# A change to a kernel

A Trainium2 kernel in raw Bass. Each change is traced through the code before it is run; then its result is given, and at the end why.

## The inputs

From the reference program:

~~~python
D_MODEL = 2048
BATCH = 1
SEQ = 256
DEPTH = 1
DEC_BATCH = 8
DEC_SEQ = 4
PAST_LEN = 2048
PAGE_SIZE = 128
D_MIX = D_MODEL
D_MLSTM = D_MIX // 2
N_HEADS = 4
HEAD_DIM = D_MLSTM // N_HEADS
D_CONV = D_MIX - D_MLSTM
CONV_WIDTH = 31
D_FF = 5632
CHUNK = 64
EPS = 1e-6
FFN_RES = 0.5
D_IN = 4 * D_MLSTM + 2 * D_CONV + 2 * N_HEADS
kernel_name = "hymba_mlstm_conformerconv_macaron_step"
_drawn_inputs = setup_inputs
def setup_inputs(seed: int = 0) -> dict:
    key = jax.random.key(seed)
    ks = iter(jax.random.split(key, 40))
    nrm = lambda shape, s: jax.random.normal(next(ks), shape, jnp.float32) * s
    gain = lambda shape: 1.0 + nrm(shape, 0.05)
    Lr = DEPTH
    b_f = jnp.broadcast_to(jnp.linspace(3.0, 6.0, N_HEADS, dtype=jnp.float32), (Lr, N_HEADS)) + nrm((Lr, N_HEADS), 0.01)
    return {
        "x_prompt": nrm((BATCH, SEQ, D_MODEL), 1.0),
        "x_sample": nrm((DEC_BATCH, DEC_SEQ, D_MODEL), 1.0),
        "state_mlstm_C": nrm((Lr, DEC_BATCH, N_HEADS, HEAD_DIM, HEAD_DIM), 0.1),
        "state_mlstm_n": nrm((Lr, DEC_BATCH, N_HEADS, HEAD_DIM), 0.1),
        "state_mlstm_m": nrm((Lr, DEC_BATCH, N_HEADS), 1.0),
        "state_conv": nrm((Lr, DEC_BATCH, CONV_WIDTH - 1, D_CONV), 0.5),
        "g_ffn1_pre": gain((Lr, D_MODEL)),
        "w_ffn1_gate": nrm((Lr, D_MODEL, D_FF), D_MODEL ** -0.5),
        "w_ffn1_up": nrm((Lr, D_MODEL, D_FF), D_MODEL ** -0.5),
        "w_ffn1_down": nrm((Lr, D_FF, D_MODEL), D_FF ** -0.5),
        "g_ffn1_post": gain((Lr, D_MODEL)),
        "g_mix_pre": gain((Lr, D_MODEL)),
        "w_in": nrm((Lr, D_MODEL, D_IN), D_MODEL ** -0.5),
        "b_igate": nrm((Lr, N_HEADS), 0.1),
        "b_fgate": b_f,
        "w_dw": nrm((Lr, CONV_WIDTH, D_CONV), CONV_WIDTH ** -0.5),
        "b_dw": nrm((Lr, D_CONV), 0.02),
        "g_conv_ln": gain((Lr, D_CONV)),
        "b_conv_ln": nrm((Lr, D_CONV), 0.02),
        "w_out": nrm((Lr, D_MIX, D_MODEL), D_MIX ** -0.5),
        "g_mix_post": gain((Lr, D_MODEL)),
        "g_ffn2_pre": gain((Lr, D_MODEL)),
        "w_ffn2_gate": nrm((Lr, D_MODEL, D_FF), D_MODEL ** -0.5),
        "w_ffn2_up": nrm((Lr, D_MODEL, D_FF), D_MODEL ** -0.5),
        "w_ffn2_down": nrm((Lr, D_FF, D_MODEL), D_FF ** -0.5),
        "g_ffn2_post": gain((Lr, D_MODEL)),
    }
def setup_inputs(seed=0):
    import zlib
    import numpy as np
    out = dict(_drawn_inputs(seed))
    spreads = {}
    factors = {'b_dw': 3.473, 'b_conv_ln': 7.614, 'g_ffn2_post': 3.455}
    for name, (base, spread) in spreads.items():
        noise = np.random.default_rng([zlib.crc32(name.encode()), seed]).standard_normal(out[name].shape)
        drawn = base * np.exp(spread * noise) if base else spread * noise
        out[name] = __import__('jax').numpy.asarray(drawn.astype(out[name].dtype))
    for name, factor in factors.items():
        out[name] = (out[name] * factor).astype(out[name].dtype)
    return out
~~~

## The kernel

This version passes the check below. Parts that the changes do not touch are left out, as marked.

~~~python
from contextlib import ExitStack
import concourse.bass as bass
import concourse.mybir as mybir
import numpy as np
F32 = mybir.dt.float32
F32R = mybir.dt.float32r
ALU = mybir.AluOpType
ACT = mybir.ActivationFunctionType
AX_X = mybir.AxisListType.X
P = 128
D_MODEL = 2048
D_FF = 5632
SEQ = 256
NB, NT = 8, 4
NS = NB * NT
TOK = SEQ + NS
H, DH = 4, 256
DC = DH // P
D_MLSTM = H * DH
D_CONV = D_MODEL - D_MLSTM
TAPS = 31
# ... lines 22 to 25 left out
CH = 8
SLOTS = 4
# ... lines 28 to 31 left out
LOOK = 3
# ... lines 33 to 39 left out
LAST_BANK = 5
LATE_BANK = (7, 6, 5, 7)
BLOCKS = (0, P, TOK - P)
FIRST = 5
# ... lines 44 to 47 left out
EARLY_P, EARLY_T = FFN_PIECES, FFN_TILES
HEAD_P, HEAD_T = EARLY_P + XC // CH, EARLY_T + 1
# ... lines 50 to 64 left out
MIX = OUT_P - HEAD_P
CONV_AT = (0, 18, 42, 66)
KEYS_AT = (8, 30, 54, 78)
GATE_O_AT = (26, 50, 74, 90)
EARLY = (1, "a0")
GATE_M = 32
# ... lines 71 to 73 left out
QUERY_AT = ((16, 4), (14, 1), (14, 1), (16, 1))
ATTEND_AT = ((17, 5), (15, 5), (15, 5), (17, 5))
# ... lines 76 to 81 stand in the diff
        for n, kind in enumerate(("a0", "b0", "a1", "b1")):
            if (h, kind) != EARLY:
                kinds[CONV_AT[h] // 2 + n] = (h, kind)
        for n, kind in enumerate(("k0", "k1", "v0", "v1", "q0", "q1")):
            kinds[KEYS_AT[h] // 2 + n] = (h, kind)
        for n, kind in enumerate(("o0", "o1")):
            kinds[GATE_O_AT[h] // 2 + n] = (h, kind)
    return kinds
TILE_KINDS = tile_kinds()
def tile_of(h, kind):
    return EARLY_T if (h, kind) == EARLY else HEAD_T + TILE_KINDS.index((h, kind))
# ... lines 93 to 96 left out
def dve_splits(g, i=None):
    if HEAD_P + MIX_FROM + LOOK <= g < HEAD_P + MIX + 8:
        return g - HEAD_P - LOOK in DVE_LO
    if i is None:
        for begin, n in ((0, 0), (EARLY_P, 4), (FFN2_P, 4)):
            if n <= g - begin <= 18:
                return g - begin not in (12, 13)
    return g % 2 == 0
# ... lines 105 to 108 left out
        self.eng, self.sem, self.base, self.k, self.i, self.per = eng, sem, 0, 0, None, 0
# ... lines 110 to 114 left out
        self.base, self.k, self.i, self.per = self.base + self.k, 0, i, per
    def leave(self, times):
        assert self.k == self.per, (self.k, self.per)
        self.base, self.k, self.i, self.per = self.base + self.per * times, 0, None, 0
def hybrid_layer_kernel(nc, stream, x_in, vecs, gate_w, gate_vec, c_in, n_in, conv_in,
                        y_out, cp_out, np_out, cs_out, ns_out, m_out, conv_out):
    with ExitStack() as ctx:
        def sb(name, shape, dt=F32):
            return ctx.enter_context(nc.sbuf_tensor(name, shape, dt))
        def sem(name):
            return ctx.enter_context(nc.semaphore(name))
# ... lines 126 to 142 left out
        scr = sb("scr", [P, 7, TOK])
        arena = [-(-nc.sbuf_base // 32) * 32]
        pad_bytes = -(-4 * PADT // 32) * 32
        def place(name, shape, dt=F32, where=None):
            t = nc.alloc_sbuf_tensor_at(name, shape, dt, offset=where if where is not None else arena[0])
            if where is None:
                arena[0] += -(-4 * int(np.prod(shape[1:])) // 32) * 32
            return t
# ... lines 151 to 159 stand in the diff
        y_at = arena[0]
        y = place("y", [P, XC, TOK])
# ... lines 162 to 166 left out
        qkvo = place("qkvo", [P, 4, DC, TOK])
        yc = place("yc", [P, CC, TOK])
        c_at = arena[0]
        C = place("C", [P, NB, DC, DH])
        lfb = place("lfb", [H, PADT], F32, c_at)
        lfm = place("lfm", [H, PADT], F32, c_at + pad_bytes)
        igp = place("igp", [H, PADT], F32, c_at + 2 * pad_bytes)
        one = place("one", [H, PADT], F32, c_at + 3 * pad_bytes)
# ... lines 175 to 185 stand in the diff
        qw = place("qw", [P, DC, 2, NS])
        assert arena[0] <= y_end, (arena, y_end)
        arena[0] = y_end
        gt = place("gt", [H, 5, TOK], F32, arena[0])
        vm_at = arena[0]
        gwt_at = vm_at + 4 * 5 * TOK
# ... lines 192 to 198 stand in the diff
        prod_at = arena[0]
        prod = place("prod", [P, NT, NB, TAPS])
# ... lines 201 to 204 left out
        both = place("both", [NS + H, SEQ + P], F32, prod_at + 4 * R_GK)
# ... lines 206 to 214 left out
        turn = place("turn", [P, 2])
        sel = place("sel", [P, NS + H])
        gv = place("gv", [H, 2 + NB])
        mout = place("mout", [H, 1 + NB])
        assert arena[0] <= nc.sbuf_usable_end, (arena, nc.sbuf_usable_end)
# ... lines 220 to 235 stand in the diff
        x_landed = [sem(f"x_landed{n}") for n in range(len(X_GROUPS))]
        half_landed, half_hi, half_lo = sem("half_landed"), sem("half_hi"), sem("half_lo")
# ... lines 238 to 244 left out
        hi_ready = sem("hi_ready")
        lo_ready = [sem(f"lo_ready{s}") for s in range(SLOTS)]
# ... lines 247 to 264 left out
        hist_landed, sigb_ready, u_ready = sem("hist_landed"), sem("sigb_ready"), sem("u_ready")
        tap_chain, red_ready, prod_ready = sem("tap_chain"), sem("red_ready"), sem("prod_ready")
# ... lines 267 to 274 stand in the diff
        sc_done, st_ready, num_done, rden_ready, ro_ready = (sem("sc_done"), sem("st_ready"), sem("num_done"),
                                                             sem("rden_ready"), sem("ro_ready"))
# ... lines 277 to 291 left out
        v_turned, v_stored, v_landed = sem("v_turned"), sem("v_stored"), sem("v_landed")
        k_turned, k_stored, late_landed = sem("k_turned"), sem("k_stored"), sem("late_landed")
# ... lines 294 to 322 left out
        def _(sp):
# ... lines 324 to 337 left out
            for s in range(SLOTS):
                x_group(5 + s)
                sp.wait_ge(lo_ready[s], 1)
                sp.dma_start(raw[:, s, :], stream[SLOTS + s]).then_inc(landed[s], 16)
            sp.dma_start(vec[:, XC:VEC], vecs[:, XC:VEC]).then_inc(vec_landed, 16)
            sp.dma_start(gwt[:, :, :], gate_w).then_inc(gates_landed, 16)
            with sp.Fori(2, PIECES // SLOTS) as m:
                for s in range(SLOTS):
                    sp.wait_ge(lo_ready[s], m * 1)
                    sp.dma_start(raw[:, s, :], stream[m * SLOTS + s]).then_inc(landed[s], 16)
            for g in range(PIECES // SLOTS * SLOTS, PIECES):
                sp.wait_ge(lo_ready[g % SLOTS], g // SLOTS)
                sp.dma_start(raw[:, g % SLOTS, :], stream[g]).then_inc(landed[g % SLOTS], 16)
# ... lines 351 to 374 left out
        def _(pe):
# ... lines 376 to 380 left out
            def piece_start(g, per, i):
                pe.wait_ge(lo_ready[g % SLOTS], at(g // SLOTS + 1, per // SLOTS, i))
# ... lines 383 to 400 left out
            def project_first(T, g, x_from):
# ... lines 402 to 424 left out
                for k in range(1, XC):
                    blocks = [(t,) + divmod(FIRST * k + t, CH) for t in range(FIRST)]
                    w = [(g + n) % SLOTS for t, n, j in blocks]
                    cols = [slice(j * P, (j + 1) * P) for t, n, j in blocks]
# ... lines 429 to 451 left out
            def token_sums(src, first, last, rest=0):
                for c, lo in enumerate(BLOCKS):
                    if rest and c == 1:
                        pe.wait_ge(sq_rest, rest)
                    mm = pe.matmul(bank[4][:, c:c + 1], src[:, lo:lo + P], ones[:, 0:1],
# ... lines 457 to 459 left out
            def post_norm(stage, banks):
# ... lines 461 to 469 left out
                for b in banks:
                    for c, lo in enumerate(BLOCKS):
                        mm = pe.transpose(bank[b][:, lo:lo + P], nfac[:, c:c + 1].broadcast_to([P, P]), ident[:, :])
                    mm.then_inc(norm_row, 1)
# ... lines 474 to 518 left out
            def gate_parts():
# ... lines 520 to 523 left out
                for r in range(XC // Q_GROUP):
                    for j in range(Q_GROUP):
                        mm = pe.matmul(bank[7][GATE_M * j:GATE_M * (j + 1), 0:TOK], gwt[:, r * Q_GROUP + j, :],
                                       x[:, r * Q_GROUP + j, :], start=r == 0, stop=r == XC // Q_GROUP - 1,
                                       skip_group_check=True, tile_position=(0, GATE_M * j))
                mm.then_inc(gates_part, 1)
            def gate_sums():
                pe.wait_ge(sel_ready, 2)
                pe.wait_ge(gates_kept, 1)
                pe.matmul(bank[7][0:NS + H, 0:TOK], sel[:, :], scr[:, 4, :], start=True, stop=True).then_inc(gates_done, 1)
            def token_columns():
# ... lines 535 to 538 left out
                for t in range(3):
                    mm = pe.matmul(bank[7][:, 2 * H * t:2 * H * (t + 1)], both[:, t * P:(t + 1) * P], turn8,
                                   start=True, stop=True)
                mm.then_inc(colT_done, 1)
            def scores(h):
                pe.wait_ge(tile_evicted, tile_of(h, "q1") + 1)
                pe.wait_ge(keys4_ready, h + 1)
# ... lines 546 to 554 left out
                for c in range(DC):
                    mm = pe.matmul(bank[7][:, SEQ + P:SEQ + P + NS], keys4[:, c, :], q[:, c, SEQ:TOK],
                                   start=(c == 0), stop=(c == DC - 1))
                mm.then_inc(sc_done, 1)
            def query_memory(h):
# ... lines 560 to 564 left out
                for r in range(NB // Q_GROUP):
                    for c in range(DC):
                        for j in range(Q_GROUP):
                            mm = pe.matmul(bank[4][NS * j:NS * (j + 1), 0:DH], qw[:, c, r, :],
# ... lines 569 to 571 left out
                mm.then_inc(qc_done, 1)
            def denominators(h):
                pe.wait_ge(st_ready, h + 1)
                pe.wait_ge(sums_ready, h + 1)
                out = bank[7]
                pe.matmul(out[:, 0:P], ones[:, :], st[:, 0:P], start=True, stop=False, skip_group_check=True)
# ... lines 578 to 584 stand in the diff
                    pe.wait_ge(mix_ready, 2 * h)
# ... lines 586 to 594 stand in the diff
            def update_memory(h, b):
                if b < 2:
# ... lines 597 to 601 left out
                for c in range(DC):
                    mm = pe.matmul(out[:, c * DH:(c + 1) * DH], k4[:, c * P:(c + 1) * P], vm[:, b, :],
                                   start=True, stop=True)
                mm.then_inc(cu_done, 1)
            def prompt_memory(h):
                pe.wait_ge(late_landed, 32)
                if h == 2:
                    pe.wait_ge(rpost_ready, 3)
                if h == 3:
                    pe.wait_ge(late_copied, 1)
# ... lines 612 to 620 stand in the diff
                pe.matmul(bank[4][:, 0:TOK], ones[:, :], ysum[:, :], start=True, stop=True).then_inc(ln_sum, 1)
            def ln_squares():
# ... lines 623 to 625 left out
            def between(p, j):
                for h in range(H):
                    k = p - KEYS_AT[h]
# ... lines 629 to 723 left out
        def _(act):
            def split_hi(g, per=0, i=None):
                if g >= PIECES:
                    return
                act.wait_ge(landed[g % SLOTS], at(16 * (g // SLOTS + 1), 16 * per // SLOTS, i))
                if g >= SLOTS or i is not None:
                    act.wait_ge(piece_done, at(g - 3, per, i))
                act.activation(whi[:, g % SLOTS, :], raw[:, g % SLOTS, :], ACT.Copy).then_inc(hi_ready, 1)
# ... lines 732 to 741 left out
            def early_operands(pre, post):
                act.activation(scr[:, 0, :], x[:, 0, :], ACT.Copy, scale=gain(pre, 0)).then_inc(old_first, 1)
                act.activation(y[:, 1, :], y[:, 1, :], ACT.Copy, scale=gain(post, 1)).then_inc(y_second, 1)
            def x_operands(g, pre, stage, splits):
                n_new, n_x = (XC - 2) * stage, XC * (stage + 1)
                act.wait_ge(norm_row, 2 * stage + 2)
                act.activation(rpost[:, :], bank[5][:, 0:TOK], ACT.Copy).then_inc(rpost_ready, 1)
                for c in range(1, XC):
# ... lines 750 to 752 left out
                    if c == 1:
                        act.wait_ge(x_ready, n_x + 1)
                        act.activation(x[:, 0, :], bank[6][:, 0:TOK], ACT.Copy).then_inc(x_first, 1)
# ... lines 756 to 759 left out
                    act.activation(xh[:, c, :], x[:, c, :], ACT.Copy, scale=gain(pre, c)).then_inc(x_hi, 1)
# ... lines 761 to 764 left out
            def first_operands():
# ... lines 766 to 768 left out
                def high(c):
                    group = [a <= c < b for a, b in X_GROUPS].index(True)
                    act.wait_ge(x_landed[group], 16)
                    act.activation(xh[:, c, :], x[:, c, :], ACT.Copy, scale=gain("g_ffn1_pre", c)).then_inc(x_hi, 1)
# ... lines 773 to 775 left out
                act.activation(whi[:, 0, 0:FIRST * P], raw[:, 0, 0:FIRST * P], ACT.Copy).then_inc(first_hi, 1)
# ... lines 777 to 780 left out
                act.activation(whi[:, 0, FIRST * P:PIECE], raw[:, 0, FIRST * P:PIECE], ACT.Copy).then_inc(hi_ready, 1)
                act.wait_ge(half_landed, 16)
                act.activation(whi[:, 1, 0:HALF], raw[:, 1, 0:HALF], ACT.Copy).then_inc(half_hi, 1)
                act.wait_ge(landed[1], 16)
                act.activation(whi[:, 1, HALF:PIECE], raw[:, 1, HALF:PIECE], ACT.Copy).then_inc(hi_ready, 1)
# ... lines 786 to 794 left out
            def ffn(g, T, f_from, sq_from, norm_at):
                for half, n in enumerate(FF_HALVES):
                    def gate_up(i, T, f, k, before, after):
# ... lines 798 to 802 left out
                        act.activation(scr[:, 2, :], scr[:, f % 2, :], ACT.Sigmoid).then_inc(sig_ready, 1)
# ... lines 804 to 806 left out
                        act.activation(hh[:, k, :], scr[:, 4, :], ACT.Copy).then_inc(h_hi, 1)
# ... lines 808 to 821 left out
                    T, g = T + 2 * n, g + UP_PIECES[half]
# ... lines 823 to 830 stand in the diff
                    if half == 0:
# ... lines 832 to 838 left out
            def last_squares(src):
                act.activation(sq[:, 1, 0:P], src[:, 0:P], ACT.Square).then_inc(sq_ready, 1)
                act.activation(sq[:, 1, P:TOK], src[:, P:TOK], ACT.Square).then_inc(sq_rest, 1)
            def down_body(g, T, tiles, n, per, i, half, sq_from, d0, norm_at):
                t = 0
                for p in range(per):
                    split_hi(g + p + LOOK, per, i)
                    if (p + 1) * CH >= (t + 1) * n:
                        if half == 1:
# ... lines 848 to 852 left out
                            if c < XC - 1:
                                act.wait_ge(tile_evicted, T + t + 1)
                                src = y[:, c, :]
                            else:
                                act.wait_ge(piece_done, g + per)
                                src = bank[LAST_BANK][:, 0:TOK]
                            act.wait_ge(ssq_added, SQ_BUFS + sq_from + c - 1)
                            if c < XC - 1:
                                act.activation(sq[:, c % 2, :], src, ACT.Square).then_inc(sq_ready, 1)
# ... lines 862 to 866 left out
                            elif c == XC - 1:
                                act.activation(y[:, c, :], src, ACT.Copy).then_inc(tile_evicted, 1)
# ... lines 869 to 876 left out
            def gate_logs():
# ... lines 878 to 880 left out
                act.activation(g_e, g_az, ACT.Exp, scale=-1.0).then_inc(e_ready, 1)
# ... lines 882 to 895 left out
            def conv_part(h, c):
                if h == 0 and c == 9:
                    act.wait_ge(tile_evicted, tile_of(0, "b1") + 1)
                    act.activation(scr[:, 2:4, :], scr[:, 5:7, :], ACT.Sigmoid).then_inc(sigb_ready, 2)
                if h and c in (4, 8):
# ... lines 901 to 903 left out
                    act.activation(scr[:, 2, :], scr[:, 1, :], ACT.Sigmoid).then_inc(sigb_ready, 1)
# ... lines 905 to 907 left out
                    act.dma_start(upad[:, :, DEC_AT:UP_W], conv_in[h]).then_inc(hist_landed, 16)
# ... lines 909 to 918 stand in the diff
            def head_part(h, k):
# ... lines 920 to 930 left out
                if k == 9:
# ... lines 932 to 937 left out
                    act.activation(wt[:, 0:SEQ], bc[:, h % 2, R_BM:R_BM + SEQ], ACT.Exp, bias=col[:, 0, h:h + 1])
                    act.activation(wt[:, SEQ:SEQ + P], bc[:, h % 2, R_BM + P:R_BM + SEQ], ACT.Exp, bias=col[:, 2, h:h + 1])
                    act.wait_ge(cap_added, h + 1)
                    act.activation(wt[:, SEQ + P:SEQ + P + NS], wt[:, SEQ + P:SEQ + P + NS], ACT.Exp,
                                   bias=col[:, 4, h:h + 1]).then_inc(w_exp, 1)
                if k == 8:
                    act.wait_ge(tile_evicted, tile_of(h, "v1") + 1)
                    if h:
                        act.wait_ge(sc_done, h)
# ... lines 947 to 991 stand in the diff
                    act.wait_ge(cu_evicted, NB * (h + 1))
                    act.dma_start(cs_out[h], C[:, :, :, :]).then_inc(cs_stored, 16)
            def gate_part(h, o):
                if o in (2, 4):
# ... lines 996 to 1001 left out
                    act.activation(qkvo[:, 3, e, :], scr[:, 3, :], ACT.Sigmoid).then_inc(osig_ready, 1)
                if o in ((7, 7) if h == H - 1 else (5, 7)):
                    for e in (0, 1) if h == H - 1 else ((o - 5) // 2,):
                        act.wait_ge(hm_ready, 2 * h + e + 1)
                        act.activation(mh[:, h * DC + e, :], bank[5 + e][:, 0:TOK], ACT.Copy).then_inc(hm_hi, 1)
            def ln_part(p):
                if p == MIX - 6:
# ... lines 1009 to 1014 left out
                    act.activation(scr[:, 0, :], yc[:, 7, :], ACT.Square).then_inc(ln_sq, 1)
                if p == MIX - 3:
                    act.wait_ge(ln_var, 1)
                    act.activation(scr[:, 2, :], scr[:, 1, :], ACT.Sqrt).then_inc(ln_sd, 1)
# ... lines 1019 to 1024 left out
                if p in (MIX + 1, MIX + 2):
# ... lines 1026 to 1028 left out
                    act.activation(xh[:, 4 * n:4 * n + 4, :], yc[:, 4 * n:4 * n + 4, :], ACT.Copy).then_inc(ln_hi, 1)
            for p in range(MIX_FROM, MIX + 8):
                split_hi(HEAD_P + p + LOOK)
                if p == MIX_FROM:
                    load_table(2, ACT.Sqrt)
                    act.wait_ge(gates_part, 1)
                    act.activation(scr[:, 4, :], bank[7][:, 0:TOK], ACT.Copy).then_inc(gates_kept, 1)
# ... lines 1036 to 1074 left out
            act.activation(y[:, XC - 1, :], last, ACT.Copy).then_inc(tile_evicted, 1)
# ... lines 1076 to 1078 left out
            act.wait_ge(v_stored, 64 * H)
            act.wait_ge(k_stored, 64 * H)
# ... lines 1081 to 1089 left out
            act.activation(rpost[:, :], bank[5][:, 0:TOK], ACT.Copy).then_inc(rpost_ready, 1)
# ... lines 1091 to 1093 left out
        def _(dve):
            chain = Chain(dve, dve_chain)
            link = chain.link
            def split_lo(g, per=0, i=None):
# ... lines 1098 to 1100 left out
                dve.tensor_tensor(wlo[:, g % SLOTS, :], raw[:, g % SLOTS, :], whi[:, g % SLOTS, :].bitcast(F32),
                                  ALU.subtract).then_inc(lo_ready[g % SLOTS], 1)
# ... lines 1103 to 1196 left out
            def evict_scaled(T, tper, i, out, k=None):
                src = bank[tile_bank(T)][:, 0:TOK]
# ... lines 1199 to 1242 left out
            def down_body(g, T, tiles, n, per, i, half, d0):
                t = 0
                for p in range(per):
                    split_lo(g + p + LOOK, per, i)
                    if (p + 1) * CH >= (t + 1) * n:
# ... lines 1248 to 1254 left out
                        src = bank[(T + t - 1) % 4][:, 0:TOK]
# ... lines 1256 to 1260 left out
            def evict(p):
                h, kind = TILE_KINDS[p // 2 - 1]
                T = HEAD_T + p // 2 - 1
                j = int(kind[1])
                src = bank[tile_bank(T)][:, 0:TOK]
                dve.wait_ge(piece_done, HEAD_P + p)
# ... lines 1267 to 1277 left out
                elif kind[0] == "v":
                    if h:
                        dve.wait_ge(k_stored, 64 * h)
# ... lines 1281 to 1309 left out
            dve.wait_ge(piece_done, HEAD_P + MIX_FROM)
# ... lines 1311 to 1350 left out
            dve.tensor_reduce(ntmp[:, 0, :].rearrange("p (r j) -> p r j", j=Q_GROUP), own, AX_X, ALU.add)
            link(dve.tensor_reduce(turn[:, 1:2], cap[:, :], AX_X, ALU.max))
            dve.tensor_reduce(turn[:, 0:1], ntmp[:, 0, :], AX_X, ALU.add).then_inc(turn_ready, 1)
            dve.tensor_scalar(turn[:, 1:2], turn[:, 1:2], 0.0, None, ALU.is_ge).then_inc(turn_ready, 1)
            def tap(h, j, k):
# ... lines 1356 to 1365 left out
                                                   op0=ALU.mult, op1=ALU.add)
# ... lines 1367 to 1373 stand in the diff
                        dve.wait_ge(red_ready, n)
                    windows = bass.AP(upad, j * UP_W + DEC_AT, [[2 * UP_W, P], [1, NT], [DEC_W, NB], [1, TAPS]])
                    taps = bass.AP(vec, V_TAP + n * TAPS, [[VEC, P], [0, NT], [0, NB], [1, TAPS]])
                    dve.tensor_tensor(prod[:, :, :, :], windows, taps, ALU.mult).then_inc(prod_ready, 1)
                    dve.wait_ge(prod_ready, n + 1)
                    y_dec = yc[:, n, SEQ:TOK].rearrange("p (b t) -> p t b", t=NT)
                    dve.tensor_reduce(y_dec, prod[:, :, :, :], AX_X, ALU.add).then_inc(red_ready, 1)
# ... lines 1381 to 1399 left out
            def head_part(h, k):
                late = LATE[h] > 0
                if k == 7 and h == 0:
                    dve.wait_ge(colT_done, 1)
                    dve.tensor_copy(col[:, :, :].rearrange("p k h -> p (k h)"), bank[7][:, 0:6 * H])\
                       .then_inc(col_ready, 1)
                    dve.wait_ge(col_ready, 1)
                if k == 8:
                    if h == 0:
# ... lines 1409 to 1438 stand in the diff
                    if h:
                        dve.wait_ge(num_done, 3 * h)
                    n, groups = Q_GROUP * NT, NB // Q_GROUP
                    w = bc[:, h % 2, R_WI:R_GK].rearrange("p (r i) -> p r i", r=groups).unsqueeze(1)
                    link(dve.tensor_tensor(bass.AP(qw, 0, [[DC * groups * NS, P], [groups * NS, DC], [NS + n, groups], [1, n]]),
                                           qkvo[:, 0, :, SEQ:TOK].rearrange("p c (r i) -> p c r i", r=groups),
# ... lines 1445 to 1452 left out
                if k == 13:
                    dve.wait_ge(sc_done, h + 1)
                    dve.wait_ge(w_ready, h + 1)
                    if h:
                        dve.wait_ge(num_done, 3 * h)
                        dve.wait_ge(ro_ready, 2 * h)
                    n = SEQ + P
                    dve.tensor_tensor(st[:, 0:n], bank[7][:, 0:n], wt[:, 0:n], ALU.mult)
                    again = bank[5][:, 0:P + NS]
                    link(dve.tensor_tensor(again, bank[7][:, SEQ:n + NS], wt[:, SEQ:n + NS], ALU.mult))
                    dve.tensor_tensor(st[:, n:n + NS].rearrange("p (r j t) -> p r j t", j=Q_GROUP, t=NT),
                                      again[:, P:P + NS].rearrange("p (r j t) -> p r j t", j=Q_GROUP, t=NT),
                                      own, ALU.add).then_inc(st_ready, 1)
                    dve.tensor_tensor(scr[:, 4, P:SEQ], again[:, 0:P], st[:, P:SEQ], ALU.add)
                    dve.tensor_tensor(scr[:, 4, SEQ:TOK], again[:, P:P + NS], qwn[:, 0, :], ALU.add)\
# ... lines 1468 to 1473 stand in the diff
                if k == 14 and h < H - 1:
                    conv_decode(h)
                if k == 15:
                    dve.wait_ge(num_done, 3 * h + 1)
                    den = bank[7][:, 0:TOK]
                    link(dve.scalar_tensor_tensor(out=scr[:, 4, :], in0=den, scalar=-1.0,
                                                  in1=bc[:, h % 2, R_EM:R_EM + TOK], op0=ALU.mult, op1=ALU.max))
                    dve.tensor_tensor(scr[:, 4, :], den, scr[:, 4, :], ALU.max).then_inc(den_ready, 1)
                    dve.wait_ge(den_ready, h + 1)
                    dve.reciprocal(scr[:, 4, :], scr[:, 4, :]).then_inc(rden_ready, 1)
                first = k - 16 - LATE[h]
                for b in ((0, 1, 2), (3, 4), (5, 6, 7))[first] if 0 <= first < 3 else ():
                    dve.wait_ge(cu_done, NB * h + b + 1)
                    src = bank[4 if b % 2 else 7][:, :]
# ... lines 1488 to 1502 left out
            def gate_part(h, o):
                late = h == H - 1
                if o in ((6,) if late else (4, 6)):
                    for e in (0, 1) if late else (o // 2 - 2,):
                        dve.wait_ge(num_done, 3 * h + 3)
                        dve.wait_ge(ro_ready, 2 * h + e + 1)
                        head = bank[5 + e][:, 0:TOK]
                        dve.tensor_tensor(head, head, qkvo[:, 3, e, :], ALU.mult).then_inc(hm_ready, 1)
                if o in ((7,) if late else (6, 8)):
                    for e in (0, 1) if late else (o // 2 - 3,):
                        dve.wait_ge(hm_hi, 2 * h + e + 1)
                        dve.tensor_tensor(ml[:, h * DC + e, :], bank[5 + e][:, 0:TOK],
                                          mh[:, h * DC + e, :].bitcast(F32), ALU.subtract).then_inc(mix_ready, 1)
            def ln_part(p):
# ... lines 1517 to 1530 left out
                if p == MIX - 3:
                    dve.wait_ge(ln_sqsum, 1)
                    dve.wait_ge(sigb_ready, 2 * H)
                    dve.tensor_scalar(scr[:, 1, :], mean, 1.0 / D_CONV, EPS, ALU.mult, ALU.add).then_inc(ln_var, 1)
# ... lines 1535 to 1548 left out
                if p in (MIX + 1, MIX + 2):
                    n = p - MIX - 1
                    dve.wait_ge(ln_hi, n + 1)
                    dve.tensor_tensor(xh[:, CC + 4 * n:CC + 4 * n + 4, :], yc[:, 4 * n:4 * n + 4, :],
                                      xh[:, 4 * n:4 * n + 4, :].bitcast(F32), ALU.subtract).then_inc(conv_ready, 1)
            for p in range(MIX_FROM, MIX + 8):
# ... lines 1555 to 1558 left out
                for h in range(H):
                    head_part(h, p - KEYS_AT[h])
# ... lines 1561 to 1563 left out
                    ln_part(p)
                split_lo(HEAD_P + p + LOOK)
# ... lines 1566 to 1572 stand in the diff
                else:
                    dve.wait_ge(piece_done, OUT_P + 8)
                out_evict(t, None)
            with dve.Fori(1, XC // 4 - 1) as i:
                for p in range(8):
                    split_lo(OUT_P + p + LOOK, 8, i)
# ... lines 1579 to 1581 left out
            for p in range(8):
                split_lo(OUT_P + p + LOOK, 8, XC // 4 - 1)
# ... lines 1584 to 1595 left out
        def _(pool):
            def split_lo(g, per=0, i=None):
# ... lines 1598 to 1600 left out
                pool.tensor_tensor(wlo[:, g % SLOTS, :], raw[:, g % SLOTS, :], whi[:, g % SLOTS, :].bitcast(F32),
                                   ALU.subtract).then_inc(lo_ready[g % SLOTS], 1)
# ... lines 1603 to 1725 left out
            def head_part(h, k):
                if k == 8:
# ... lines 1728 to 1731 left out
                    pool.tensor_tensor(wt[:, SEQ + P:SEQ + P + NS], bc[:, h % 2, R_BM + SEQ:R_BM + TOK], cap[:, :], ALU.add)\
                        .then_inc(cap_added, 1)
                    pool.wait_ge(tile_evicted, tile_of(h, "k1") + 1)
                    if h:
                        pool.wait_ge(nn_ready, h)
                        pool.wait_ge(k_turned, h)
                    for c in range(DC):
                        last = pool.tensor_tensor(scr[:, 5 + c, :], qkvo[:, 1, c, :], bc[:, h % 2, R_GK:R_GK + TOK], ALU.mult)
                    last.then_inc(kg_ready, 1)
                if k == 10:
                    pool.wait_ge(w_exp, h + 1)
# ... lines 1743 to 1748 stand in the diff
                    pool.wait_ge(rden_ready, h + 1)
                    pool.wait_ge(osig_ready, 2 * h + e + 1)
                    pool.tensor_tensor(qkvo[:, 3, e, :], qkvo[:, 3, e, :], scr[:, 4, :], ALU.mult).then_inc(ro_ready, 1)
            for p in range(MIX_FROM, MIX + 8):
                split_lo(HEAD_P + p + LOOK)
# ... lines 1754 to 1759 left out
                for h in range(H):
                    conv_part(h, p - CONV_AT[h])
                    head_part(h, p - KEYS_AT[h])
# ... lines 1763 to 1787 left out
def _pieces(w, order):
    chunks = w.reshape(w.shape[0] // P, P, w.shape[1] // P, P)
    flat = np.array(order).reshape(-1, CH, 2)
# ... lines 1791 to 1806 left out
def kernel(**inputs):
# ... lines 1808 to 1813 left out
    per = D_MLSTM // P
# ... lines 1815 to 1829 left out
    col = lambda v: v.reshape(-1, P).T
# ... lines 1831 to 1863 left out
~~~

## The check

Each version is built for the chip and then run in the instruction-level simulator with its race detector on. The run must end, and the outputs must be finite and agree with the reference within bounds. A version can fail by a data race, a semaphore race, a deadlock, NaN or inf, wrong values, a read of memory that it has not written, or a refusal by the build. The simulator fills memory that was never written with NaN and refuses most reads of bytes that still belong to an earlier tile.

## Change 1, to the kernel above

~~~diff
--- before.py
+++ after.py
@@ -76,6 +76,8 @@
 MIX_FROM = (FIRST - 1) * XC // CH
 DVE_LO = {h + k for h in KEYS_AT[1:3] for k in (12, 13, 14, 20, 21)} | {h + k for h in KEYS_AT[:1] for k in (18, 20)} | {MIX + k for k in (-9, -6, -5, -4, -1, 0, 1, 2, 4)}
 Q_GROUP = 4
+VBLOCKS = DC * SEQ // NS
+DBLOCKS = 2 * DC
 def tile_kinds():
     kinds = [None] * (H * HEAD_TILES - 1)
     for h in range(H):
@@ -151,9 +153,8 @@
         xl_at = arena[0]
         xl = place("xl", [P, XC, TOK], F32R)
         row_copy = nc.dram_tensor("row_copy", [H, ROWS], F32, kind="Internal").ap()
-        turned_v = nc.dram_tensor("turned_v", [SEQ // NS, NS, DC, H, P // NS, NS], F32, kind="Internal").ap()
-        turned_d = nc.dram_tensor("turned_d", [H, NS, 2, DC, P // NS, NS], F32, kind="Internal").ap()
-        turned_k = nc.dram_tensor("turned_k", [SEQ // NS, NS, DC, H, P // NS, NS], F32, kind="Internal").ap()
+        turned_v = nc.dram_tensor("turned_v", [VBLOCKS + DBLOCKS, NS, H, P // NS, NS], F32, kind="Internal").ap()
+        turned_k = nc.dram_tensor("turned_k", [VBLOCKS, NS, H, P // NS, NS], F32, kind="Internal").ap()
         mix_at = arena[0]
         hh = place("hh", [P, FF_HALVES[0], TOK], F32R)
         hl = place("hl", [P, FF_HALVES[0], TOK], F32R)
@@ -175,11 +176,11 @@
         mrun = place("mrun", [H, PADT], F32, c_at + 4 * pad_bytes)
         cpr = place("cpr", [P, DC, DH])
         bc = place("bc", [P, 2, ROWS])
-        vtok = place("vtok", [P, 2, DH])
+        vtok = place("vtok", [P, DC, 2, P])
         k4 = place("k4", [P, DH], F32R)
         v4 = place("v4", [P, DH], F32R)
         vs = place("vs", [P, DH])
-        kraw = place("kraw", [P, DH])
+        dec = place("dec", [P, 2, DH])
         wt = place("wt", [P, SEQ + P + NS])
         st = place("st", [P, SEQ + P + NS])
         col = place("col", [P, 6, H])
@@ -192,7 +193,7 @@
         gwt = place("gwt", [P, XC, GATE_M], F32, gwt_at)
         assert gwt_at + 4 * XC * GATE_M <= vm_at + 4 * NB * DH
         vm = place("vm", [P, NB, DH], F32R)
-        late_kv = place("late_kv", [P, 2, 2, H * DH], F32, xl_at)
+        late_kv = place("late_kv", [P, 2, DC, 2, H * P], F32, xl_at)
         late_c = place("late_c", [P, H, DC, DH], F32, vm_at)
         upad_at = arena[0]
         upad = place("upad", [P, 2, UP_W])
@@ -220,16 +221,15 @@
         rowc, rowg = both[0:H, :], both[NS:NS + H, :]
         def squares(h):
             flat = prod[:, :, :, :].rearrange("p t b k -> p (t b k)") if h < H - 1 else bc[:, 0, :]
-            return flat[:, 0:DC * SEQ].rearrange("p (c s) -> p c s", c=DC)
-        def dec_squares(h):
-            flat = prod[:, :, :, :].rearrange("p t b k -> p (t b k)") if h < H - 1 else bc[:, 0, :]
-            return flat[:, DC * SEQ:DC * (SEQ + 2 * NS)].rearrange("p (n a) -> p n a", a=NS)
-        key_squares = qkvo[:, 2, :, :].rearrange("p c t -> p (c t)")[:, 0:DC * SEQ].rearrange("p (c s) -> p c s", c=DC)
+            return flat[:, 0:(VBLOCKS + DBLOCKS) * NS].rearrange("p (q a) -> p q a", a=NS)
+        key_squares = qkvo[:, 2, :, :].rearrange("p c t -> p (c t)")[:, 0:DC * SEQ].rearrange("p (q a) -> p q a", a=NS)
+        def over(blocks, n):
+            per = SEQ // NS
+            return blocks[:, per * n:per * (n + 1), :].rearrange("p q a -> p (q a)")
         ysum = rpost
         own = bass.AP(ident, 0, [[P, P], [Q_GROUP * NT, NB // Q_GROUP], [NS + NT, Q_GROUP], [1, NT]])
         qct = sq[:, :, :].rearrange("p a t -> p (a t)")[:, 0:DH]
         keys4 = cpr[:, 0, :].rearrange("p (c m) -> p c m", c=DC)
-        vraw = cpr[:, 1, :]
         psum = ctx.enter_context(nc.psum_tensor("bank", [P, 8, 512], F32))
         bank = [psum[:, i, :] for i in range(8)]
         landed = [sem(f"piece_landed{s}") for s in range(SLOTS)]
@@ -267,8 +267,7 @@
         conv_done, ysum_added = sem("conv_done"), sem("ysum_added")
         w_exp, w_ready, wz_ready, mask_ready = sem("w_exp"), sem("w_ready"), sem("wz_ready"), sem("mask_ready")
         dec_hi, dec_lo, vm_ready = sem("dec_hi"), sem("dec_lo"), sem("vm_ready")
-        keys4_ready, d_turned, d_stored, d_landed = (sem("keys4_ready"), sem("d_turned"), sem("d_stored"),
-                                                     sem("d_landed"))
+        keys4_ready, dec_landed, dec_part = sem("keys4_ready"), sem("dec_landed"), sem("dec_part")
         qw_ready, den_ready = sem("qw_ready"), sem("den_ready")
         qc_done, qc_evicted, cu_done, cu_evicted = (sem("qc_done"), sem("qc_evicted"), sem("cu_done"),
                                                     sem("cu_evicted"))
@@ -578,7 +577,7 @@
                 pe.matmul(out[:, P:TOK], ones[:, :], scr[:, 4, P:TOK], start=False, stop=True, skip_group_check=True)\
                     .then_inc(num_done, 1)
             def attend(h):
-                pe.wait_ge(v_landed, 32 * (h + 1))
+                pe.wait_ge(v_landed, 16 * (h + 1))
                 pe.wait_ge(sums_ready, h + 1)
                 pe.wait_ge(qc_evicted, h + 1)
                 if h:
@@ -586,9 +585,9 @@
                 for e in range(DC):
                     out = bank[5 + e]
                     cols = slice(e * P, (e + 1) * P)
-                    pe.matmul(out[:, 0:SEQ], vtok[:, 0, cols], st[:, 0:SEQ], start=True, stop=False,
+                    pe.matmul(out[:, 0:SEQ], vtok[:, e, 0, :], st[:, 0:SEQ], start=True, stop=False,
                               skip_group_check=True)
-                    pe.matmul(out[:, P:SEQ], vtok[:, 1, cols], st[:, SEQ:SEQ + P], start=False, stop=True,
+                    pe.matmul(out[:, P:SEQ], vtok[:, e, 1, :], st[:, SEQ:SEQ + P], start=False, stop=True,
                               skip_group_check=True)
                     pe.matmul(out[:, SEQ:TOK], qct[:, cols], st[:, SEQ + P:SEQ + P + NS], start=False, stop=True,
                               skip_group_check=True).then_inc(num_done, 1)
@@ -612,9 +611,9 @@
                 out = bank[LATE_BANK[h]]
                 for c in range(DC):
                     for t in range(2):
-                        v = late_kv[:, 0, t, :].rearrange("p (c h e) -> p c h e", c=DC, h=H)[:, :, h, :]
-                        mm = pe.matmul(out[:, c * DH:(c + 1) * DH], late_kv[:, 1, t, (c * H + h) * P:(c * H + h + 1) * P],
-                                       v, start=(t == 0), stop=(t == 1))
+                        own = slice(h * P, (h + 1) * P)
+                        mm = pe.matmul(out[:, c * DH:(c + 1) * DH], late_kv[:, 1, c, t, own], late_kv[:, 0, :, t, own],
+                                       start=(t == 0), stop=(t == 1))
                 mm.then_inc(late_done, 1)
             def ln_mean():
                 pe.wait_ge(ysum_added, 2 * H)
@@ -823,8 +822,8 @@
                     if half == 1 and norm_at == 4:
                         act.wait_ge(piece_done, g)
                         for m, a in enumerate((turned_v, turned_k)):
-                            rows_of = a.rearrange("j b c h i a -> (j b) (c h i a)").rearrange("(p t) e -> p t e", p=P)
-                            act.dma_start(late_kv[:, m, :, :], rows_of).then_inc(late_landed, 16)
+                            act.dma_start(late_kv[:, m, :, :, :].rearrange("p c t e -> p (c t) e"),
+                                          by_token(a[0:VBLOCKS]).rearrange("p n h i a -> p n (h i a)")).then_inc(late_landed, 16)
                     tiles = 4 if half == 0 else 8
                     per = tiles * n // CH
                     loops = XC // tiles
@@ -909,10 +908,11 @@
                 if c == (14 if h == 0 else 11):
                     act.wait_ge(u_ready, 2 * h + 2)
                     act.dma_start(conv_out[h], upad[:, :, SEQ:UP_W]).then_inc(conv_stored, 16)
+            def by_token(blocks):
+                return blocks.rearrange("(n j) b h i a -> (j b) n h i a", j=P // NS)
             def store_squares(a, h, src, stored):
                 for i in range(P // NS):
-                    act.dma_start(a[:, :, :, h, i, :].rearrange("j b c a -> b c j a"),
-                                  src[NS * i:NS * (i + 1), :, :].rearrange("b c (j a) -> b c j a", a=NS))\
+                    act.dma_start(a[:, :, h, i, :].rearrange("q b a -> b q a"), src[NS * i:NS * (i + 1), :, :])\
                        .then_inc(stored, 16)
             def spread_rows(h):
                 act.dma_start(bc[:, h % 2, :], row_copy[h:h + 1, :].broadcast_to([P, ROWS])).then_inc(bc_landed[h % 2], 16)
@@ -947,45 +947,38 @@
                     act.activation(keys4.rearrange("p c (j t) -> p c j t", j=P // NS), four(qkvo[:, 1, :, SEQ:TOK]),
                                    ACT.Copy).then_inc(keys4_ready, 1)
                 if k == 9:
-                    act.wait_ge(d_turned, h + 1)
-                    for i in range(P // NS):
-                        act.dma_start(turned_d[h][:, :, :, i, :].rearrange("b n c a -> b (n c) a"),
-                                      dec_squares(h)[NS * i:NS * (i + 1), :, :]).then_inc(d_stored, 16)
-                if k == 10:
                     act.wait_ge(v_turned, h + 1)
                     store_squares(turned_v, h, squares(h), v_stored)
                 if k == 11:
-                    act.wait_ge(d_stored, 64 * (h + 1))
+                    act.wait_ge(v_stored, 64 * (h + 1))
                     if h:
                         act.wait_ge(dec_lo, h)
+                        act.wait_ge(num_done, 3 * h)
                     for j in range(P // NS):
-                        for n, t in enumerate((vraw, kraw)):
-                            act.dma_start(t[NS * j:NS * (j + 1), :], turned_d[h][:, n, :, :, :].rearrange("b c i a -> b (c i a)"))\
-                               .then_inc(d_landed, 16)
-                if k == 12:
-                    act.wait_ge(v_stored, 64 * (h + 1))
-                    if h:
-                        act.wait_ge(num_done, 3 * h)
-                    for t in range(2):
-                        half = turned_v[4 * t:4 * t + 4, :, :, h, :, :].rearrange("j b c i a -> (j b) c (i a)")
-                        act.dma_start(vtok[:, t, :].rearrange("p (c e) -> p c e", c=DC), half).then_inc(v_landed, 16)
-                if k == 19:
-                    act.wait_ge(k_turned, h + 1)
-                    store_squares(turned_k, h, key_squares, k_stored)
-                if k == 12:
-                    act.wait_ge(d_landed, 128 * (h + 1))
+                        rows_of = turned_v[VBLOCKS:VBLOCKS + DBLOCKS, :, h, :, :].rearrange("q b i a -> b q (i a)")
+                        act.dma_start(dec[NS * j:NS * (j + 1), :, :].rearrange("p n (c e) -> p (n c) e", c=DC), rows_of)\
+                           .then_inc(dec_landed, 16)
+                    act.dma_start(vtok[:, :, :, :].rearrange("p c t e -> p (c t) e"),
+                                  by_token(turned_v[0:VBLOCKS])[:, :, h, :, :].rearrange("p n i a -> p n (i a)"))\
+                       .then_inc(v_landed, 16)
+                if k == 13:
+                    act.wait_ge(dec_landed, 64 * (h + 1))
                     act.wait_ge(col_ready, 1)
                     act.wait_ge(turn_ready, 2)
                     if h:
                         act.wait_ge(cu_done, NB * h)
                         act.wait_ge(qc_evicted, h)
-                    act.activation(vs[:, :], vraw, ACT.Copy, scale=turn[:, 1:2])
-                    act.activation(v4[:, :], vraw, ACT.Copy, scale=col[:, 5, h:h + 1])
-                    act.activation(k4[:, :], kraw[:, :], ACT.Copy).then_inc(dec_hi, 1)
-                if k in (13, 14):
+                    act.activation(vs[:, :], dec[:, 0, :], ACT.Copy, scale=turn[:, 1:2])
+                    act.activation(v4[:, :], dec[:, 0, :], ACT.Copy, scale=col[:, 5, h:h + 1])
+                    act.activation(k4[:, :], dec[:, 1, :], ACT.Copy).then_inc(dec_hi, 1)
+                    act.activation(dec[:, 0, :], dec[:, 0, :], ACT.Copy, scale=col[:, 5, h:h + 1]).then_inc(dec_hi, 1)
+                if k == 19:
+                    act.wait_ge(k_turned, h + 1)
+                    store_squares(turned_k, h, key_squares, k_stored)
+                if k in (14, 15):
                     act.wait_ge(dec_lo, h + 1)
                     act.wait_ge(mask_ready, 1)
-                    for b in range(4 * (k - 13), 4 * (k - 12)):
+                    for b in range(4 * (k - 14), 4 * (k - 13)):
                         act.activation(vm[:, b, :], v4[:, :].bitcast(F32), ACT.Copy, scale=mask[:, b:b + 1])\
                            .then_inc(vm_ready, 1)
                 if k == 20 + LATE[h]:
@@ -1367,7 +1360,6 @@
                 ins.then_inc(tap_chain, 1)
             def conv_decode(h):
                 dve.wait_ge(v_stored, 64 * min(h + 1, H - 1))
-                dve.wait_ge(d_stored, 64 * min(h + 1, H - 1))
                 for j in range(2):
                     n = 2 * h + j
                     if n:
@@ -1409,30 +1401,19 @@
                         dve.wait_ge(rows_stored, 32)
                     else:
                         dve.wait_ge(v_stored, 64 * h)
-                        dve.wait_ge(d_stored, 64 * h)
                     dve.wait_ge(tile_evicted, tile_of(h, "v1") + 1)
                     for c in range(DC):
-                        last = dve.transpose(out=squares(h)[:, c, :], in_=qkvo[:, 2, c, 0:SEQ])
-                    last.then_inc(v_turned, 1)
+                        dve.transpose(out=over(squares(h), c), in_=qkvo[:, 2, c, 0:SEQ])
                     for n in range(2):
                         for c in range(DC):
-                            last = dve.transpose(out=dec_squares(h)[:, DC * n + c, :], in_=qkvo[:, 2 - n, c, SEQ:TOK])
-                    last.then_inc(d_turned, 1)
+                            last = dve.transpose(out=squares(h)[:, VBLOCKS + DC * n + c, :], in_=qkvo[:, 2 - n, c, SEQ:TOK])
+                    last.then_inc(v_turned, 1)
                 if k == 18:
                     dve.wait_ge(kg_ready, h + 1)
-                    dve.wait_ge(d_turned, h + 1)
+                    dve.wait_ge(v_turned, h + 1)
                     for c in range(DC):
-                        last = dve.transpose(out=key_squares[:, c, :], in_=scr[:, 5 + c, 0:SEQ])
+                        last = dve.transpose(out=over(key_squares, c), in_=scr[:, 5 + c, 0:SEQ])
                     last.then_inc(k_turned, 1)
-                if k == 13:
-                    dve.wait_ge(dec_hi, h + 1)
-                    for r in (NS, 3 * NS):
-                        dve.scalar_tensor_tensor(out=v4[r:r + NS, :], in0=vraw[r:r + NS, :],
-                                                 scalar=col[r:r + NS, 5, h:h + 1], in1=v4[r:r + NS, :].bitcast(F32),
-                                                 op0=ALU.mult, op1=ALU.subtract)
-                    half = slice(2 * NS, P)
-                    dve.tensor_tensor(k4[half, :], kraw[half, :], k4[half, :].bitcast(F32), ALU.subtract)\
-                       .then_inc(dec_lo, 1)
                 if k == 12:
                     dve.wait_ge(tile_evicted, tile_of(h, "q1") + 1)
                     dve.wait_ge(bc_landed[h % 2], 16 * (h // 2 + 1))
@@ -1468,6 +1449,7 @@
                        .then_inc(sums_ready, 1)
                 if k == (16 if late else 15):
                     dve.wait_ge(qc_done, h + 1)
+                    dve.wait_ge(dec_hi, 2 * h + 1)
                     dve.wait_ge(turn_ready, 2)
                     dve.scalar_tensor_tensor(out=qct[:, :], in0=bank[4][:, 0:DH], scalar=turn[:, 0:1], in1=vs[:, :],
                                              op0=ALU.mult, op1=ALU.add).then_inc(qc_evicted, 1)
@@ -1566,7 +1548,6 @@
             def out_evict(t, i):
                 dve.tensor_copy(y[:, at(t, 4, i), :], bank[(OUT_T + t) % 4][:, 0:TOK]).then_inc(tile_evicted, 1)
             dve.wait_ge(v_stored, 64 * H)
-            dve.wait_ge(d_stored, 64 * H)
             for t in range(4):
                 if t < 3:
                     dve.wait_ge(out0_done, t + 1)
@@ -1743,6 +1724,21 @@
                     diag = wt[:, 0:2 * SEQ - P].rearrange("p (k l) -> p k l", l=P)[:, 0:3:2, :]
                     pool.affine_select(out=diag, in_=diag, compare_op=ALU.is_ge, fill=0.0, base=0,
                                        pattern=[[0, 2], [1, P]], channel_multiplier=-1).then_inc(w_ready, 1)
+                if k == 13:
+                    g = HEAD_P + KEYS_AT[h] + k + LOOK
+                    while dve_splits(g):
+                        g -= 1
+                    pool.wait_ge(lo_ready[g % SLOTS], g // SLOTS + 1)
+                    pool.wait_ge(w_ready, h + 1)
+                    pool.wait_ge(dec_hi, 2 * (h + 1))
+                    for n, r in enumerate((NS, 3 * NS)):
+                        pool.tensor_tensor(v4[r:r + NS, :], dec[r:r + NS, 0, :], v4[r:r + NS, :].bitcast(F32), ALU.subtract)\
+                            .then_inc(dec_part, 1)
+                        pool.wait_ge(dec_part, 2 * h + n + 1)
+                    half = slice(2 * NS, P)
+                    pool.tensor_tensor(k4[half, :], dec[half, 1, :], k4[half, :].bitcast(F32), ALU.subtract)\
+                        .then_inc(dec_lo, 1)
+                    pool.wait_ge(dec_lo, h + 1)
             def gate_part(h, o):
                 if o in (3, 5):
                     e = (o - 3) // 2
~~~

### Trace

1. Hunks in order.
 - Constants `VBLOCKS` = 2·256/32 = 16, `DBLOCKS` = 4.
 - DRAM `turned_v` becomes [20, 32, 4, 4, 32], `turned_k` [16, ...], `turned_d` goes.
 - `vtok` [P, 2, 2, 128]; `kraw` becomes `dec` [P, 2, 256].
 - `late_kv` [P, 2, 2, 2, 512]; `squares` holds 20 blocks of 32 columns; `over` added; `vraw` (`cpr[:, 1, :]`) goes.
 - Semaphores `d_turned`, `d_stored`, `d_landed` become `dec_landed`, `dec_part`.
 - PE: `attend` waits 16 per head; operands of `attend` and `prompt_memory` reindexed.
 - ACT: late load, `store_squares`, k == 9, 11, 13, 14, 15 rearranged.
 - DVE: transposes merged under `v_turned`, the k == 13 split removed, a `dec_hi` wait at 15/16.
 - Pool: the split at k == 13.

2. Space. `vtok` stays 512 floats per partition. `kraw` had 256 floats and `dec` has 512, so growth is 1024 bytes inside the region ended by `assert arena[0] <= y_end`. `late_kv` stays 2048 floats. `cpr` keeps its shape although its second half is now unused by these lines. The region's total needs left-out constants (such as `ROWS`) and cannot be formed. From y: XC·TOK·4 = 16·288·4 = 18432 bytes; `y_end` is unseen. Growth is small.

3. Block layout. Does the transpose of values fill the same blocks that the DRAM reads name? `over(squares, c)` is blocks 8c to 8c+7, flattened to 256 columns; `dve.transpose` works on 32×32 squares (the Trainium skill's Vector page says so). Block q = 8c+j at partition 32i+b holds token 32j+b, feature 32i+a of chunk c. `store_squares` writes `a[q, b, h, i, a]` from partition 32i+b: consistent. For values it passes 20 blocks to a 20-block tensor; for keys 16 to 16.

4. `by_token`: `(n j) b h i a -> (j b) n h i a` with j = 4. Block q = 4n + j, so n runs 0 to 3, where n = 2c + t, since 8c + 4t + j. The partition is 32j+b, the token within half t. The `vtok` destination `p (c t) e` is [128, 4, 128]; the source, head chosen, is [128, 4, (i a)=128]. Shapes match. `(j b)` with q stride 32·512 and b stride 512: j stride is 32 b-strides, so merging is legal. For n, q stride times 4. `attend` reads `vtok[:, e, t, :]`, that is chunk e, half t: the former columns.

5. `late_kv[:, m]` viewed `p (c t) e`, e = 512 = (h i a). `prompt_memory` takes `late_kv[:, 0, :, t, own]`, [128, 2, 128], free sizes 256 in order c, e, equal to the former v. The output slice is 256 columns flat, as before with a three-dimensional moving operand. `own` is assigned inside `prompt_memory` and so is local there; the outer `own` AP serves DVE and is not rebound. `by_token` is used in the earlier `ffn` body, yet called only when FFN2 runs, after the def in the enclosing function body; `conv_part`'s sibling definitions show the same scope. The def precedes the later call.

6. Does `late_kv` loading see stored data? `act.wait_ge(v_stored, 64 * H)` and k_stored remain on ACT. `v_stored` gets four stores ×16 = 64 per head. FFN2 runs after these waits.

7. Decode blocks. Blocks 16+2n+c hold `qkvo[:, 2-n, c, SEQ:TOK]`: n = 0 values, n = 1 keys. The read `q b i a -> b q (i a)` gives [32, 4, 128] into `dec[32j.., n, (c e)]` viewed `(n c) e`: consistent. Four DMAs give 64, matching `dec_landed, 64 * (h + 1)`. All four can finish in any order, but the wait wants their full sum, and the next head's are issued after.

8. Storage lifetimes. `squares(h)` is `prod` for h < 3: 20·32 = 640 floats; prod is 4·8·31 = 992. Head 3 uses `bc[:, 0, :]`; formerly 512+128 = 640 floats, identical. `conv_decode` waits v_stored, which now covers the decode blocks. The DVE write at k == 8 waits `v_stored, 64 * h`; the tail also waits it. Does removing `d_turned` matter for key transposes? At k = 18 `key_squares` overwrites `qkvo[:, 2]` after `v_turned`, whose increment rides the last of six DVE transposes.

9. Increment on the last only: DVE is strict FIFO, and earlier transposes finish before the last completes; the previous code relied on the last of two or four. At most the transposes here write disjoint blocks. Keys for n = 1 read `qkvo[:, 1, c, SEQ:TOK]`; is k1 evicted? Kinds order places k0,k1,v0,v1 and the wait names v1. Unchanged.

10. `vtok` reuse: the ACT load at k == 11 waits `num_done, 3 * h` (three per head: one denominator, two attends). `dec` reuse: writes at k == 11 of head h wait `dec_lo, h`. Other readers of `dec`: ACT's own four activations and Pool's three. Pool's `dec_lo` comes after `dec_hi` 2(h+1), which covers ACT's in-order fourth. Pool's v4 reads of `dec` are chained by `dec_part` before the k4 instruction. Closed.

11. The new in-place activation `dec[:,0] = dec[:,0]*col`: earlier ACT reads vs and v4 read the unscaled data. Is it ordered after them on ACT? A write after read on one engine, with no wait between; the in-place element-by-element form has the same access pattern. The first three do not write `dec`. ScalarE output to `dec` is fp32, and `v4` is F32R rounding of the same product: low = dec·s − round(dec·s), matching the former multiply-subtract.

12. `dec_hi` counts 2 per head: DVE waits 2h+1 for `vs`, reached at the k4 activation of head h; Pool waits 2h+2. Can 2h+1 be met by anything else? Head h's first is the (2h+1)th, all from ACT in order. `vs` of the next head waits `qc_evicted, h`. Formerly DVE's own k == 13 wait covered `vs`; the new wait replaces it. PE's `query_memory` and `update_memory` waits are partly unseen; vm waits `vm_ready`.

13. v4 reuse: head h+1's ACT v4 write versus Pool's split of head h: ACT waited `dec_lo` at k 11, and vm's ACT reads come before PE's `cu_done`, which ACT waits for. Pool's k4 write versus PE: `cu_done, NB * h` is waited on ACT before `dec_hi`. ACT vm reads v4 after `dec_lo, h + 1`, which follows Pool's own waits on the two parts.

14. Pool operands: SBUF only, legal; start partitions 32, 96 with 32 rows, and 64 with 64 rows. Both inputs and output start at the same partition. The Pool wait loop: `while dve_splits(g): g -= 1` finds Pool's latest split at or before piece p+3, already issued before? In the Pool loop `split_lo(HEAD_P + p + LOOK)` is at the top, so that piece is issued. `lo_ready[g % SLOTS]` ≥ g//4+1 counts one per four pieces: right. Can another increment of that slot satisfy it? Slot g%4 is next written at g+4, whose DMA itself waits `lo_ready`. It can be ahead only harmlessly.

15. Deadlock test, head 0, KEYS_AT 8, k = 13 is p = 21. Pool waits `dec_hi` from ACT at p = 21, which waits `dec_landed`, `col_ready` (DVE k = 7) and `turn_ready`, `cu_done` of earlier heads. ACT at p = 21 has done split_hi for p+3 first. ACT at k = 14 (p = 22) waits `dec_lo`, from Pool at p = 21. Pool at 21 also waits `w_ready`, its own k = 10 instruction. DVE at k = 13 needs `sc_done`, `w_ready`; at 16 `qc_done`, `dec_hi`. ATTEND_AT is (17,5) or (15,5): PE needs `qc_evicted` and `sums_ready`. For heads 1 and 2 (LATE perhaps 0) DVE k = 15 waits qc_done (QUERY_AT 14) and `dec_hi`, done by ACT k = 13. No cycle. vm is ready one step later (k 14, 15); PE's `update_memory` positions are unseen, but they wait rather than assume an index.

16. Does an ACT order hazard arise from moving `cu_done, NB * h` from k = 12 to 13? For h = 1 it is p = 43; head 0's updates run near k = 16 to 20 of head 0, before. Head 0's `cu_evicted` work is on DVE around p ≤ 30. Fine.

17. ACT's k = 11 waits now merge both loads on `v_stored`, its own earlier DMAs: no cycle. `num_done, 3 * h` was at k = 12; head h−1's attend at k = 15 is p = 69 against p = 89 for head 3. Closed.

18. Forecast: ordering is covered throughout the printed lines. The riskiest access is ACT's in-place scaling of `dec[:, 0, :]` with Pool's reading; `pool.wait_ge(dec_hi, 2 * (h + 1))` closes it. Remaining doubt is the 1024 bytes before `y_end` and unseen PE waits. The expected outcome is a pass.

Verdict before the run: it passes the check (chance of passing: 77 in 100).

### Result

The version passed the check. It also gave the right result on a Trainium2 chip.

## Why change 1 passed

A near version failed with a data race:

~~~text
RaceCondition: Serialization hazard (Pool instruction with Q7 core 2 reading SBUF partitions 32-47 then Pool instruction with Q7 core 0 reading SBUF partitions 32-47): the earlier instruction is Pool instruction #250 and engine Pool is only synchronized with Pool instructions through #246 when the current instruction issues; two Q7 cores both reading, or both writing, the same 16 SBUF partitions at the same time can corrupt data and hang the Pool engine (seen on trn2 hardware). Make the Pool engine wait for the earlier instruction's completion before it issues the current one.
Earlier instruction:
[cut]
~~~

From that version to this one:

~~~diff
--- before.py
+++ after.py
@@ -268,5 +268,5 @@
         w_exp, w_ready, wz_ready, mask_ready = sem("w_exp"), sem("w_ready"), sem("wz_ready"), sem("mask_ready")
         dec_hi, dec_lo, vm_ready = sem("dec_hi"), sem("dec_lo"), sem("vm_ready")
-        keys4_ready, dec_landed = sem("keys4_ready"), sem("dec_landed")
+        keys4_ready, dec_landed, dec_part = sem("keys4_ready"), sem("dec_landed"), sem("dec_part")
         qw_ready, den_ready = sem("qw_ready"), sem("den_ready")
         qc_done, qc_evicted, cu_done, cu_evicted = (sem("qc_done"), sem("qc_evicted"), sem("cu_done"),
@@ -1450,4 +1450,5 @@
                 if k == (16 if late else 15):
                     dve.wait_ge(qc_done, h + 1)
+                    dve.wait_ge(dec_hi, 2 * h + 1)
                     dve.wait_ge(turn_ready, 2)
                     dve.scalar_tensor_tensor(out=qct[:, :], in0=bank[4][:, 0:DH], scalar=turn[:, 0:1], in1=vs[:, :],
@@ -1725,10 +1726,18 @@
                                        pattern=[[0, 2], [1, P]], channel_multiplier=-1).then_inc(w_ready, 1)
                 if k == 13:
+                    g = HEAD_P + KEYS_AT[h] + k + LOOK
+                    while dve_splits(g):
+                        g -= 1
+                    pool.wait_ge(lo_ready[g % SLOTS], g // SLOTS + 1)
+                    pool.wait_ge(w_ready, h + 1)
                     pool.wait_ge(dec_hi, 2 * (h + 1))
-                    for r in (NS, 3 * NS):
-                        pool.tensor_tensor(v4[r:r + NS, :], dec[r:r + NS, 0, :], v4[r:r + NS, :].bitcast(F32), ALU.subtract)
+                    for n, r in enumerate((NS, 3 * NS)):
+                        pool.tensor_tensor(v4[r:r + NS, :], dec[r:r + NS, 0, :], v4[r:r + NS, :].bitcast(F32), ALU.subtract)\
+                            .then_inc(dec_part, 1)
+                        pool.wait_ge(dec_part, 2 * h + n + 1)
                     half = slice(2 * NS, P)
                     pool.tensor_tensor(k4[half, :], dec[half, 1, :], k4[half, :].bitcast(F32), ALU.subtract)\
                         .then_inc(dec_lo, 1)
+                    pool.wait_ge(dec_lo, h + 1)
             def gate_part(h, o):
                 if o in (3, 5):
~~~

The place most easily broken is the new Pool block at `k == 13`, where Pool takes over the low-part split from DVE. Its three subtracts start at partitions 32, 96 and 64, while the neighbouring Pool instructions work from other starts. The rule comes from the message: two Q7 cores must not read, or write, the same 16 partitions at once, and Pool must wait for the earlier instruction's completion. In a Pool compute instruction the cores are counted from the operand's start partition. Core 2 of an instruction starting at 0 therefore serves partitions 32-47, and so does core 0 of one starting at 32.

The message names exactly that pair: core 2, then core 0, on 32-47. The likely pair is the preceding full-height `split_lo` subtract and the first `v4[r:r + NS, :]` subtract; the cut message does not show them.

The near version had only `dec_hi` before the subtracts and nothing between or after them. This version adds `pool.wait_ge(lo_ready[g % SLOTS], g // SLOTS + 1)` for the latest Pool split, `pool.wait_ge(w_ready, h + 1)` for the mask, a `dec_part` wait after each v4 subtract, and `pool.wait_ge(dec_lo, h + 1)` before the next instruction. The pairs after the first report are not run. The near hunk also adds a DVE wait on `dec_hi`, which orders `vs`, a different matter.

The trace in hindsight. Step 14 came nearest, but did not reach the cause: it read the `lo_ready` loop as a piece-count question and never said why Pool must wait for its own earlier subtract. Step 10 took `dec_part` as ordering `dec` reads, without the Q7 cores.

Step 12, "Formerly DVE's own k == 13 wait covered `vs`", is right.

Step 14, "`split_lo(HEAD_P + p + LOOK)` is at the top", agrees with the printed Pool loop.

Step 18 names ACT's in-place scaling as riskiest; the near run points to Pool's start partitions instead.

The pass settles the space doubt of step 2. Steps 12 and 15 rested partly on unseen PE lines, which the simulator run also met without a fault.

One number is false: step 2's "`late_kv` stays 2048 floats". It has 2·2·1024 = 4096 floats per partition before the change and 2·2·2·512 = 4096 after, so its size is unchanged, as the step concludes.

To carry over. When work moves to Pool as instructions with differing start partitions, map each one's Q7 cores from its start and check that Pool waits for completion between neighbours that put different cores on the same 16 partitions.
